# A change to a kernel

A Trainium2 kernel in raw Bass. Each change is traced through the code before it is run; then its result is given, and at the end why.

## The inputs

From the reference program:

~~~python
D_MODEL = 1024
BATCH = 1
SEQ = 512
DEPTH = 2
DEC_BATCH = 8
DEC_SEQ = 8
PAST_LEN = 512
PAGE_SIZE = 128
HEAD_DIM = 64
ROPE_DIM = HEAD_DIM // 4
ROPE_THETA = 500000.0
NSA_HEADS = 8
NSA_KV_HEADS = 2
NSA_GROUP = NSA_HEADS // NSA_KV_HEADS
CMP_BLOCK = 32
CMP_STRIDE = 16
SEL_BLOCK = 64
N_SEL = 8
WINDOW = 512
Q_BLOCK = 128
LRU_WIDTH = D_MODEL // 2
LRU_BLOCKS = 8
LRU_BLOCK_DIM = LRU_WIDTH // LRU_BLOCKS
LRU_C = 8.0
SHORT_CONV = 4
SSD_HEADS = 16
SSD_HEAD_DIM = 64
SSD_INNER = SSD_HEADS * SSD_HEAD_DIM
SSD_GROUPS = 2
SSD_STATE = 128
SSD_CHUNK = 64
SSD_CONV_DIM = SSD_INNER + 2 * SSD_GROUPS * SSD_STATE
GLA_HEADS = 4
GLA_DK = 128
GLA_DV = 128
GLA_RANK = 16
GLA_TAU = 16.0
GLA_CHUNK = 32
D_FF = 2816
FFN_CONV = 3
N_EVEN = (DEPTH + 1) // 2
N_ODD = DEPTH // 2
ALPHA = (2.0 * DEPTH) ** 0.25
BETA = (8.0 * DEPTH) ** -0.25
LN_EPS = 1e-5
NEG = -1e30
EV_Q = NSA_HEADS * HEAD_DIM
EV_KV = 6 * NSA_KV_HEADS * HEAD_DIM
EV_GATE = 3 * NSA_HEADS
EVEN_OUT = EV_Q + LRU_WIDTH
~~~

The reference program's inputs, by name, type and shape:

~~~text
x_prompt: float32 [1, 512, 1024]
x_sample: float32 [8, 8, 1024]
cache_nsa_kv: float32 [1, 40, 128, 4, 2, 64]
cache_nsa_win: float32 [1, 8, 512, 2, 2, 64]
state_lru_h: float32 [1, 8, 512]
state_lru_conv: float32 [1, 8, 3, 512]
state_ssd: float32 [1, 8, 16, 64, 128]
state_ssd_conv: float32 [1, 8, 3, 1536]
state_gla: float32 [1, 8, 4, 128, 128]
state_ffn_conv: float32 [2, 8, 2, 5632]
page_table: int32 [8, 4]
w_in_even: float32 [1, 1024, 2328]
w_out_even: float32 [1, 1024, 1024]
nsa_cmp_w: float32 [1, 32, 2, 2]
lru_conv_w: float32 [1, 4, 512]
lru_conv_b: float32 [1, 512]
lru_w_gates: float32 [1, 2, 8, 64, 64]
lru_b_gates: float32 [1, 2, 512]
lru_lambda: float32 [1, 512]
w_in_odd: float32 [1, 1024, 4640]
w_out_odd: float32 [1, 1536, 1024]
ssd_conv_w: float32 [1, 4, 1536]
ssd_conv_b: float32 [1, 1536]
ssd_dt_bias: float32 [1, 16]
ssd_a_log: float32 [1, 16]
ssd_d: float32 [1, 16]
ssd_norm_w: float32 [1, 1024]
gla_w_alpha: float32 [1, 16, 512]
gla_b_alpha: float32 [1, 512]
gla_norm_w: float32 [1, 128]
ffn_w_up: float32 [2, 1024, 5632]
ffn_conv_w: float32 [2, 3, 5632]
ffn_conv_b: float32 [2, 5632]
ffn_w_down: float32 [2, 2816, 1024]
ln_mix_g: float32 [2, 1024]
ln_mix_b: float32 [2, 1024]
ln_ffn_g: float32 [2, 1024]
ln_ffn_b: float32 [2, 1024]
~~~

## The kernel

This version passes the check below. Parts that the changes do not touch are left out, as marked.

~~~python
from contextlib import ExitStack
import numpy as np
import concourse.bass as bass
from concourse import mybir
F32 = mybir.dt.float32
I32 = mybir.dt.int32
F32R = mybir.dt.float32r
ALU = mybir.AluOpType
ACT = mybir.ActivationFunctionType
AX = mybir.AxisListType.X
P = 128
D = 1024
KD = D // P
TP, NB, TS = 512, 8, 8
NS = NB * TS
T = TP + NS
HT = T // 2
TT = 5
DH = 64
# ... lines 20 to 27 left out
GCH = 32
NH = 16
def tok(tt):
    n = P if tt < 4 else NS
    return slice(P * tt, P * tt + n), n
# ... lines 33 to 89 left out
    c, at, out = constants(), 0, {}
# ... lines 91 to 94 left out
def split_free(ap, **dims):
    names = list(dims)
    return ap.rearrange(f"p ({' '.join(names)}) -> p {' '.join(names)}", **dims)
class Net:
    def __init__(self, nc, ctx, io):
        self.nc, self.ctx, self.io = nc, ctx, io
# ... lines 101 to 103 left out
        self.ps = ctx.enter_context(nc.psum_tensor("ps", [P, 8, 512], F32))
# ... lines 105 to 109 left out
        self.ident = ctx.enter_context(self.buf("ident_t", [P, P]))
    def store(self, eng, dst, src):
        eng.dma_start(dst, src).then_inc(self.stored, 16)
        self.n_stored += 16
    def all_stored(self, eng):
        eng.wait_ge(self.stored, self.n_stored)
    def buf(self, name, shape, dtype=F32):
        self.n_bufs += 1
        return self.nc.sbuf_tensor(f"{name}_{self.n_bufs}", shape, dtype)
    def sem(self, name):
        self.n_sems += 1
        self.live.append(self.nc.alloc_semaphore(name=f"{name}_{self.n_sems}"))
        return self.live[-1]
# ... lines 123 to 130 left out
    def bank(self, b, parts=P):
        return self.ps[0:parts, b, :]
class Chain:
    def __init__(self, eng, sem):
        self.eng, self.sem, self.n = eng, sem, 0
    def __call__(self, ins):
        self.n += 1
        ins.then_inc(self.sem, 1)
        self.eng.wait_ge(self.sem, self.n)
# ... lines 140 to 143 left out
        def _(sp):
            sp.dma_start(net.x[:], net.io["x"]).then_inc(landed, 16)
            sp.dma_start(net.ones[:], net.io["ones"]).then_inc(landed, 16)
            sp.dma_start(net.ident[:], net.io["ident"]).then_inc(landed, 16)
            sp.wait_ge(landed, 48)
def even_project(net, qkv, gates, c):
    nc, io = net.nc, net.io
# ... lines 151 to 157 left out
        exp_done, order = net.sem("exp_done"), net.sem("order")
        with nc.Block() as block:
            @block.sync
            def _(sp):
                for i, n in enumerate(NQ):
                    if i >= 2:
                        sp.wait_ge(prod, TT * (i - 1))
                    sp.dma_start(w[:, i % 2, :, 0:n], io["w_even_tok"][:, :, 512 * i:512 * i + n]).then_inc(w_landed[i % 2], 16)
# ... lines 166 to 217 left out
    nc, io = net.nc, net.io
    turned, copied_q, copied_k = net.sem("turned"), net.sem("copied_q"), net.sem("copied_k")
# ... lines 220 to 246 left out
        def _(act):
            for tt in range(TT):
                cols, m = tok(tt)
                act.wait_ge(turned, tt + 1)
                src = split_free(net.bank((tt % 2) * 2), j=4, n=P)[:, :, 0:m]
                if tt == 4:
                    for j in range(4):
                        act.activation(qTs[:, :, j, :], src[:, j, :].rearrange("p (b t) -> p b t", t=TS), ACT.Copy, scale=DH ** -0.5)
                act.activation(qT[:, :, cols], src, ACT.Copy, scale=DH ** -0.5).then_inc(copied_q, 1)
        @block.vector
        def _(dve):
            for tt in range(TT):
                cols, m = tok(tt)
                dve.wait_ge(turned, tt + 1)
                dve.tensor_copy(kT[:, :, cols], split_free(net.bank((tt % 2) * 2 + 1), j=4, n=P)[:, 0:2, 0:m]).then_inc(copied_k, 1)
def compress_weights(net, wc, wv4, c, ce):
    nc = net.nc
    order = net.sem("order")
# ... lines 265 to 267 left out
        def _(sp):
            sp.dma_start(ce[:], net.io["cmp_w"]).then_inc(landed, 16)
# ... lines 270 to 282 left out
        sb = lambda n, s: st.enter_context(net.buf(n, s))
        ckT, cvd = sb("ckT", [P, 32]), sb("cvd", [P, 2, 4, DH])
        sc, mx, sm, pT = sb("sc", [P, 8, 32]), sb("mx", [P, 8]), sb("sm", [P, 8]), sb("pT", [P, 2, P])
        blocks, order, scored, centred = net.sem("blocks"), net.sem("order"), net.sem("scored"), net.sem("centred")
        exped, probs, turned, turned_in, summed = (net.sem(n) for n in ("exped", "probs", "turned", "turned_in", "summed"))
# ... lines 288 to 316 left out
            def _(act):
                for qt in range(4):
                    act.wait_ge(centred, qt + 1)
                    act.activation(sc[:], sc[:], ACT.Exp).then_inc(exped, 1)
                    act.wait_ge(turned, qt + 1)
                    act.activation(pT[:], net.ps[:, 3, 0:256], ACT.Copy).then_inc(turned_in, 1)
# ... lines 323 to 349 left out
def prompt_attention(net, qkv, gates, qT, kT, on, c):
    nc = net.nc
    units = [(br, qt, j, h) for br in range(2) for qt in range(4) for j in range(4) for h in range(2)]
    N = len(units)
    with ExitStack() as st:
        sb = lambda n, s: st.enter_context(net.buf(n, s))
        probs, pT = sb("probs", [P, 2, 512]), sb("pT", [P, 2, 512])
        nmx, sums, tmp = sb("nmx", [P, 2]), sb("sums", [P, 2, 8]), sb("tmp", [P, 4, 2, DH])
        mx = sb("mxp", [P, 2])
        scored, maxed, exped, turned, turned_in, summed, added, order = (
            net.sem(n) for n in ("scored", "maxed", "exped", "turned", "turned_in", "summed", "added", "order"))
# ... lines 361 to 438 left out
class Steps:
    def __init__(self, sem, names):
        self.sem, self.at = sem, {n: i + 1 for i, n in enumerate(names)}
    def after(self, eng, name):
        eng.wait_ge(self.sem, self.at[name])
    def done(self, ins):
        ins.then_inc(self.sem, 1)
def sample_attention(net, qkv, gates, kT, qTs, wc, cat, c):
    nc, io = net.nc, net.io
# ... lines 448 to 455 left out
    step = Steps(net.sem("steps_done"), names)
    with ExitStack() as st:
        sb = lambda n, s, d=F32: st.enter_context(net.buf(n, s, d))
# ... lines 459 to 468 left out
        ids_landed, past_landed, order = net.sem("ids_landed"), net.sem("past_landed"), net.sem("order")
# ... lines 470 to 607 left out
    turned, copied = net.sem("turned"), net.sem("copied")
    with net.nc.Block() as block:
        @block.tensor
        def _(pe):
            for qt in range(4):
                for j in range(4):
                    mm = pe.transpose(net.ps[:, qt, P * j:P * j + P], on[:, qt, P * j:P * j + P], net.ident[:])
                mm.then_inc(turned, 1)
        @block.scalar
        def _(act):
            for qt in range(4):
                act.wait_ge(turned, qt + 1)
                act.activation(cat[:, 0:4, P * qt:P * qt + P], split_free(net.bank(qt), j=4, n=P), ACT.Copy).then_inc(copied, 1)
def products(net, pe, out_bank, w, x, kt, m=P):
# ... lines 622 to 626 left out
    def __init__(self, net, st, w_dram, n_tiles, kt, slots=3):
        self.net, self.w_dram, self.slots = net, w_dram, slots
        self.per = -(-kt // 8)
# ... lines 630 to 655 left out
        lo, hi = (0, self.slots) if m is None else (self.slots + m * self.per, self.slots + (m + 1) * self.per)
# ... lines 657 to 677 left out
        self.src, self.high, self.low = src, high, low
# ... lines 679 to 687 left out
    def __init__(self, net, st, norm=True):
        self.net, self.norm, self.splits = net, norm, st is not None
# ... lines 690 to 693 left out
        self.x_done, self.order = net.sem("x_done"), net.sem("x_order")
    def on_vector(self, dve):
        net, link = self.net, Chain(dve, self.order)
# ... lines 697 to 709 left out
def both(net, b, m=P):
    return net.ps[0:m, b:b + 2, 0:HT]
def wide(net, b, m=P):
# ... lines 713 to 736 left out
    nc, io = net.nc, net.io
# ... lines 738 to 740 left out
        sb = lambda n, s: st.enter_context(net.buf(n, s))
# ... lines 742 to 752 left out
        (small_landed, copied, conved, gated, gates_out, stepped, gelued, order, act_order, sqrts, tanhs, halo, lam1, lam2, prep) = (
            net.sem(n) for n in ("small_landed", "copied", "conved", "gated", "gates_out", "stepped", "gelued", "order",
                                 "act_order", "sqrts", "tanhs", "halo", "lam1", "lam2", "prep"))
        with nc.Block() as block:
            @block.sync
            def _(sp):
                for dst, name in ((small, "lru_small"), (hist, "lru_hist"), (h0, "lru_h0"), (wg, "lru_wg")):
                    sp.dma_start(dst[:], io[name]).then_inc(small_landed, 16)
                for m in range(8):
                    wt.load(sp, m)
# ... lines 763 to 879 left out
            def _(sp):
                net.store(sp, io["lru_tails"], tails[:])
                net.store(sp, io["lru_hlast"], hlast[:])
                net.all_stored(sp)
# ... lines 884 to 894 left out
    nc, io = net.nc, net.io
    with ExitStack() as st:
        sb = lambda n, s: st.enter_context(net.buf(n, s))
# ... lines 898 to 900 left out
        gb_landed, z_done, order = net.sem("gb_landed"), net.sem("z_done"), net.sem("order")
# ... lines 902 to 904 left out
            def _(sp):
                sp.dma_start(net.gb[:], io[ln_name][layer]).then_inc(gb_landed, 16)
                for i in range(len(wt.chunks)):
                    wt.load(sp, i)
                sp.wait_ge(gb_landed, 16)
# ... lines 910 to 969 left out
def ffn(net, layer):
    nc, io = net.nc, net.io
    CC = conv_cols(3)
    N = CC - 2
    with ExitStack() as st:
        sb = lambda n, s: st.enter_context(net.buf(n, s))
# ... lines 976 to 989 left out
                def _(sp):
                    sp.dma_start(par[:], io["ffn_par"][layer]).then_inc(small_landed, 16)
                    sp.dma_start(tails[:], io["ffn_hist"][layer]).then_inc(small_landed, 16)
                    for m in range(2 * FM):
                        wt.load(sp, m)
# ... lines 995 to 1008 left out
                def _(pe):
                    for m in range(2 * FM):
                        if m >= 4:
                            pe.wait_ge(copied, m - 3)
                        wt.multiply(pe, m, 2 * (m % 4), net.high, net.low, fin.ready)
# ... lines 1014 to 1082 left out
                def _(sp):
                    net.store(sp, io["ffn_tails"][layer], tails[:])
                    net.all_stored(sp)
        project_and_norm(net, io[f"w_down{layer}"], FM, lambda k: gh[:, k, :], lambda k: gl[:, k, :], None, "ln_ffn", layer)
def odd_mixer(net, cat):
    nc, io = net.nc, net.io
    CC = conv_cols(4)
    N = CC - 3
    with ExitStack() as st:
        sb = lambda n, s: st.enter_context(net.buf(n, s))
# ... lines 1093 to 1095 left out
        xbc = sb("xbc", [P, 12, T])
# ... lines 1097 to 1106 left out
def odd_project(net, cpk, small, zt, xbc, dtr, ga, vtok, qk):
    nc, io = net.nc, net.io
    CC = conv_cols(4)
    N = CC - 3
    M = 36
    with ExitStack() as st:
        sb = lambda n, s: st.enter_context(net.buf(n, s))
# ... lines 1114 to 1120 left out
        small_landed, prod, copied, conved, order, halo, silued, v_turned, v_kept = (
            net.sem(n) for n in ("small_landed", "prod", "copied", "conved", "order", "halo", "silued", "v_turned", "v_kept"))
        with nc.Block() as block:
            @block.sync
            def _(sp):
                loads = ((par, "ssd_conv_par"), (hist, "ssd_hist"), (cpk, "odd_consts"), (small, "odd_small"), (w16, "w_odd16"))
                for dst, name in loads:
                    sp.dma_start(dst[:], io[name]).then_inc(small_landed, 16)
                for m in range(M):
                    wt.load(sp, m)
# ... lines 1131 to 1154 left out
            def _(pool):
                pool.wait_ge(small_landed, 80)
                pool.memset(ub[:, :, 0:3], 0.0)
                for m in range(12):
                    if m >= 2:
                        pool.wait_ge(conved, 2 * (m - 1))
                    pool.tensor_copy(conv_parts(ub[:, m % 2, :], 4)[2], hist[:, m]).then_inc(halo, 1)
# ... lines 1162 to 1234 left out
            def _(sp):
                net.store(sp, io["ssd_tails"], tails[:])
                net.all_stored(sp)
def gla(net, c, small, ga, vtok, qk):
    nc, io = net.nc, net.io
    H = 4
    NC = TP // GCH
    b_al = small[:, 36:40]
    with ExitStack() as st:
        sb = lambda n, s: st.enter_context(net.buf(n, s))
        la, cum, ke = sb("la", [P, H, T]), sb("cum", [P, H, T]), sb("ke", [P, H, T])
# ... lines 1246 to 1253 left out
        step = Steps(net.sem("steps_done"), ["alpha", "biased", "abs", "logs", "cum", "exp_up", "q_done", "exp_down",
                                             "k_done", "left", "exp_left", "kd_done", "turned", "kdt_done"])
        small_landed, order, act_order = net.sem("small_landed"), net.sem("order"), net.sem("act_order")
        state_landed = net.sem("state_landed")
# ... lines 1258 to 1261 left out
        with nc.Block() as block:
            @block.sync
            def _(sp):
                sp.dma_start(wa[:], io["w_alpha"]).then_inc(small_landed, 16)
                sp.dma_start(ss[:], io["gla_s0"]).then_inc(state_landed, 16)
                sp.wait_ge(state_landed, 16)
            @block.tensor
            def _(pe):
# ... lines 1270 to 1275 left out
                for tt in range(TT):
                    cols, m = tok(tt)
# ... lines 1278 to 1281 left out
            def _(act):
                step.after(act, "alpha")
                for h in range(H):
                    ins = act.activation(halves(la[:, h, :]), both(net, 2 * h), ACT.Identity, bias=b_al[:, h:h + 1])
# ... lines 1286 to 1299 left out
                for tt in range(TT):
                    _, m = tok(tt)
                    ins = act.activation(kdt[0:m, tt, :], net.ps[0:m, tt, :], ACT.Copy)
                step.done(ins)
            @block.vector
            def _(dve):
# ... lines 1306 to 1310 left out
                for h in range(H):
                    ins = dve.tensor_tensor_scan(cum[:, h, :], c["gla_keep"], la[:, h, :], 0.0, ALU.mult, ALU.add)
# ... lines 1313 to 1318 left out
                for (x, e, y, n, w) in zip(chunks(cum), ends(cum), chunks(la), (NC, NB), (GCH, TS)):
                    for h in range(H):
                        ins = dve.tensor_tensor(y[:, h], e[:, h, :, None].broadcast_to([P, n, w]), x[:, h], ALU.subtract)
# ... lines 1322 to 1324 left out
        scored, masked, o_done, o_kept, inter_done, kv_done, stepped, kdm_done, kv_used = (
            net.sem(n) for n in ("scored", "masked", "o_done", "o_kept", "inter_done", "kv_done", "stepped", "kdm_done", "kv_used"))
        zeroed, squared, normed, root, rms_used, order, made = (net.sem(n) for n in ("zeroed", "squared", "normed", "root", "rms_used", "order", "made"))
        A, O, KV = (0, 1), (2, 3), (4, 5)
        with nc.Block() as block:
            @block.tensor
            def _(pe):
                pe.wait_ge(zeroed, 1)
                n = 0
                for tt in range(TT):
                    cols, m = tok(tt)
                    if tt >= 2:
                        pe.wait_ge(masked, tt - 1)
# ... lines 1338 to 1340 left out
                    pe.wait_ge(masked, tt + 1)
# ... lines 1342 to 1346 left out
                    for ch in range(4 if tt < 4 else NB):
                        lo, w = (GCH * ch, GCH) if tt < 4 else (TS * ch, TS)
                        if n >= 2:
                            pe.wait_ge(kv_used, n - 1)
                        if tt == 4:
                            pe.wait_ge(kdm_done, ch + 1)
                        for h in range(H):
                            if tt < 4:
                                lhs, rhs = kdt[lo:lo + w, tt, P * h:P * h + P], vtok[lo:lo + w, tt, P * h:P * h + P]
                            else:
                                lhs, rhs = kdm[:, ch % 2, P * h:P * h + P], vtok[0:NS, 4, P * h:P * h + P]
                            mm = pe.matmul(net.ps[:, KV[n % 2], P * h:P * h + P], lhs, rhs, start=True, stop=True)
                        mm.then_inc(kv_done, 1)
                        if tt < 4:
                            pe.wait_ge(kv_used, n)
# ... lines 1362 to 1375 left out
            def _(act):
                for tt in range(TT):
                    cols, m = tok(tt)
                    act.wait_ge(inter_done, 4 * (tt + 1) if tt < 4 else 16 + NB)
                    act.activation(o[:, :, cols], split_free(net.bank(O[tt % 2]), h=H, n=P)[:, :, 0:m], ACT.Copy).then_inc(o_kept, 1)
                act.wait_ge(o_kept, TT)
                for h in range(H):
                    act.activation(ke[:, h, :], o[:, h, :], ACT.Square).then_inc(squared, 1)
                for h in range(H):
                    act.wait_ge(rms_used, h + 1)
                    act.activation(cum[:, h, :], cum[:, h, :], ACT.Sqrt).then_inc(root, 1)
            @block.gpsimd
            def _(pool):
                for b in range(NB):
                    if b >= 2:
                        pool.wait_ge(kv_done, 16 + b - 1)
                    pool.tensor_scalar(kdm[:, b % 2, :], kdt[0:NS, 4, :], c["of_b"][0:NS, b:b + 1], 1.0, ALU.mult, ALU.mult).then_inc(kdm_done, 1)
            @block.vector
            def _(dve):
                link = Chain(dve, order)
                dve.memset(sp_[:], 0.0).then_inc(zeroed, 1)
                n = 0
                for tt in range(TT):
                    cols, m = tok(tt)
                    mask = (c["upto_g"] if tt < 4 else c["upto_s"])[0:m, None, 0:m].broadcast_to([m, H, m])
                    dve.wait_ge(scored, tt + 1)
                    dve.tensor_tensor(att[0:m, tt % 2, :, 0:m], split_free(net.ps[0:m, A[tt % 2], :], h=H, n=P)[:, :, 0:m], mask, ALU.mult).then_inc(masked, 1)
                    for ch in range(4 if tt < 4 else NB):
                        dve.wait_ge(kv_done, n + 1)
                        dve.wait_ge(inter_done, n + 1)
                        if n == 0:
                            dve.wait_ge(zeroed, 1)
                        elif tt < 4:
                            dve.wait_ge(kv_used, n)
                        for h in range(H):
                            s = sp_[:, h, :] if tt < 4 else ss[:, ch, h, :]
                            ins = dve.scalar_tensor_tensor(s, s, dec[:, h, n:n + 1], net.ps[:, KV[n % 2], P * h:P * h + P], ALU.mult, ALU.add)
                        ins.then_inc(kv_used, 1)
                        n += 1
                dve.wait_ge(squared, H)
                for h in range(H):
                    dve.wait_ge(normed, h + 1)
                    dve.tensor_scalar(halves(cum[:, h, :]), both(net, 6 if h % 2 else 0), 1.0 / P, EPS, ALU.mult, ALU.add).then_inc(rms_used, 1)
                for h in range(H):
                    dve.wait_ge(root, h + 1)
                    link(dve.reciprocal(cum[:, h, :], cum[:, h, :]))
                    link(dve.scalar_tensor_tensor(gg[:, h, :], gg[:, h, :], small[:, 35:36], o[:, h, :], ALU.mult, ALU.mult))
                    link(dve.tensor_tensor(gg[:, h, :], gg[:, h, :], cum[:, h, :], ALU.mult))
            @block.sync
            def _(sp):
                sp.wait_ge(kv_used, 16 + NB)
# ... lines 1427 to 1451 stand in the diff
                sp.dma_start(hs_s[:], io["ssd_h0"]).then_inc(state_landed, 16)
                sp.wait_ge(state_landed, 16)
            @block.vector
            def _(dve):
                link = Chain(dve, order)
                link(dve.tensor_scalar(dtr[:], dtr[:], small[0:NH, 0:1], None, ALU.add))
                step.done(dve.scalar_tensor_tensor(e[:], dtr[:], -1.0, dtr[:], ALU.mult, ALU.max))
                step.after(dve, "e_done")
                log1p(dve, link, e[:], w[:], w2[:], dt[:])
                link(dve.scalar_tensor_tensor(dt[:], dtr[:], 0.0, dt[:], ALU.max, ALU.add))
                link(dve.tensor_scalar(w[:], dt[:], na[:], -1.0, ALU.mult, ALU.mult))
                link(dve.tensor_tensor_scan(cum[:], c["ssd_keep"][0:NH, :], w[:], 0.0, ALU.mult, ALU.add))
                link(dve.tensor_copy(al[:, 0:NC], cum[:, SCH - 1:TP:SCH]))
                link(dve.tensor_copy(al[:, NC:], cum[:, TP + TS - 1:T:TS]))
                dve.tensor_tensor(w2[:, 0:TP].rearrange("p (c n) -> p c n", n=SCH), al[:, 0:NC, None].broadcast_to([NH, NC, SCH]),
# ... lines 1467 to 1479 stand in the diff
                step.after(act, "biased")
                step.done(act.activation(e[:], e[:], ACT.Exp, scale=-1.0))
                step.after(act, "left")
                step.done(act.activation(w2[:], w2[:], ACT.Exp))
                step.after(act, "DL_sum")
                step.done(act.activation(DL[:].rearrange("p h c -> p (h c)"), net.ps[:, 0, 0:192], ACT.Exp))
                for j in range(8):
                    step.after(act, (j, "EA_sum"))
                    step.done(act.activation(halves(EA[:, j, :]), both(net, 2 + 2 * (j % 2)), ACT.Exp))
            @block.tensor
            def _(pe):
                step.after(pe, "diag_done")
                step.done(pe.matmul(net.ps[:, 0, 0:192], net.ones[0:NH, :], diag[:].rearrange("p h c -> p (h c)"), start=True, stop=True))
# ... lines 1493 to 1630 stand in the diff
            def _(dve):
                link = Chain(dve, order)
                for j in range(8):
                    link(dve.scalar_tensor_tensor(cat[:, j, :], xbc[:, j, :], small[:, 2 + j:3 + j], cat[:, j, :], ALU.mult, ALU.add))
                    dve.tensor_tensor(cat[:, j, :], cat[:, j, :], zt[:, j, :], ALU.mult).then_inc(gated, 1)
                dve.wait_ge(summed, 8)
                r = xbc[:, 0, :]
                dve.tensor_scalar(halves(r), both(net, 0), 1.0 / 1024, EPS, ALU.mult, ALU.add).then_inc(root, 1)
                dve.wait_ge(root, 2)
# ... lines 1640 to 1643 left out
            def _(act):
                for j in range(8):
                    act.wait_ge(gated, j + 1)
                    act.activation(zt[:, j, :], cat[:, j, :], ACT.Square).then_inc(squared, 1)
                act.wait_ge(root, 1)
                act.activation(xbc[:, 0, :], xbc[:, 0, :], ACT.Sqrt).then_inc(root, 1)
            @block.tensor
            def _(pe):
                for j in range(8):
                    pe.wait_ge(squared, j + 1)
                    for a in range(2):
                        mm = pe.matmul(net.ps[:, a, 0:HT], net.ones[:], zt[:, j, HT * a:HT * a + HT], start=(j == 0), stop=(j == 7), skip_group_check=True)
                    mm.then_inc(summed, 1)
# ... lines 1657 to 1659 left out
        sb = lambda n, s: st.enter_context(net.buf(n, s))
# ... lines 1661 to 1665 left out
            def _(sp):
                sp.dma_start(cpk[:], net.io["even_consts"]).then_inc(landed, 16)
                sp.wait_ge(landed, 16)
# ... lines 1669 to 1685 left out
        def _(dve):
            fin.on_vector(dve)
        @block.sync
        def _(sp):
            for k in range(KD):
                sp.wait_ge(fin.x_done, k + 1)
                net.store(sp, net.io["y"][:, k, :], net.x[:, k, :])
            net.all_stored(sp)
# ... lines 1694 to 1700 left out
        net = Net(nc, ctx, io)
# ... lines 1702 to 1785 left out
def undo(r):
    y = r["y"].transpose(2, 1, 0).reshape(T, D)
    back = lambda a: np.moveaxis(a, (0, 1), (-1, -2)).reshape(a.shape[2:] + (-1,))
    lt, lh, st = r["lru_tails"], r["lru_hlast"], r["ssd_tails"]
    sp = lambda a, n: a[:, :, n:].reshape(P, a.shape[1], NB, n)
# ... lines 1791 to 1797 left out
    hp, hs = r["ssd_s_p"], r["ssd_s_s"]
# ... lines 1799 to 1814 left out
    io = {}
    for name, a in arrays.items():
        io[name] = nc.dram_tensor(f"in_{name}", a.shape, mybir.dt.from_np(a.dtype), kind="ExternalInput").ap()
    for name, shape in OUTS.items():
        io[name] = nc.dram_tensor(f"out_{name}", shape, F32, kind="ExternalOutput").ap()
# ... lines 1820 to 1823 left out
~~~

## The check

Each version is built for the chip and then run in the instruction-level simulator with its race detector on. The run must end, and the outputs must be finite and agree with the reference within bounds. A version can fail by a data race, a semaphore race, a deadlock, NaN or inf, wrong values, a read of memory that it has not written, or a refusal by the build. The simulator fills memory that was never written with NaN and refuses most reads of bytes that still belong to an earlier tile. The race detector takes semaphore waits and drains, with what follows from them, as order. Queue order serves between TensorE's matmuls and transposes, except in the row-tile case below; on another engine it does not order a compute instruction's write after an earlier compute instruction's read, whatever the distance. It also counts as data races, when nothing orders them, two engines on one PSUM bank and 32-partition quadrant, reads included; two matmuls from different row tiles of one tiling mode into one bank and quadrant; and two Pool instructions in which different Q7 cores both read or both write the same 16 partitions, the cores being counted from each operand's start partition. A wait on an engine's compute instruction covers its earlier compute instructions. Most reads of SBUF or PSUM bytes last written under another tensor's name are refused, padding included.

## Change 1, to the kernel above

~~~diff
--- before.py
+++ after.py
@@ -1427,25 +1427,252 @@
                 net.store(sp, io["gla_s_p"], sp_[:])
                 net.store(sp, io["gla_s_s"], ss[:])
                 net.all_stored(sp)
+def ssd_chunks(net, c, xbc, cum, per, DL, hs_p, hs_s, cat):
+    nc, io = net.nc, net.io
+    TILE = [4, 0, 1, 2, 3]
+    SLOTS = 4 * TT
+    XS, BCB, D, Y, OFF, KV = 0, 2, (3, 4), 5, 7, (1, 6)
+    kv_at = {s: [] for s in range(SLOTS)}
+    kv_no, n_kv = {}, 0
+    for s in range(4, SLOTS):
+        n, q = divmod(s, 4)
+        for key in ([("p", n, q - 2)] if q >= 2 else []) + [("s", (s - 4) // 2, s % 2)]:
+            kv_at[s].append((n_kv, key))
+            kv_no[key] = n_kv
+            n_kv += 1
+    with ExitStack() as st:
+        sb = lambda n, s: st.enter_context(net.buf(n, s))
+        xdt, xdd, xdd_s = sb("xdt", [P, 2, 1024]), sb("xdd", [P, 2, 1024]), sb("xdd_s", [NS, 1024])
+        bt, cbm, btm = sb("bt", [P, 2, 2, P]), sb("cbm", [P, 2, 2, P]), sb("btm", [NS, NB, 2, P])
+        L = sb("L", [P, 3, 4, P])
+        (zeroed, order, decays, clamped, exped, mixed, y_done, y_summed, off_done, xs_turned, xdt_done, xdd_done, bcb_done,
+         b_kept, cb_kept, btm_done, hp_decayed, hs_decayed, kv_done, kv_used) = (net.sem(n) for n in (
+             "zeroed", "order", "decays", "clamped", "exped", "mixed", "y_done", "y_summed", "off_done", "xs_turned", "xdt_done",
+             "xdd_done", "bcb_done", "b_kept", "cb_kept", "btm_done", "hp_decayed", "hs_decayed", "kv_done", "kv_used"))
+        with nc.Block() as block:
+            @block.tensor
+            def _(pe):
+                def sum_decays(s):
+                    n, q = divmod(s, 4)
+                    cols, m = tok(TILE[n])
+                    if s >= 2:
+                        pe.wait_ge(clamped, s - 1)
+                    for i in range(4):
+                        mm = pe.matmul(net.ps[0:m, D[s % 2], P * i:P * i + m], split_free(c["one_head"], h=NH, n=P)[0:NH, 4 * q + i, 0:m],
+                                       cum[:, cols], start=True, stop=True)
+                    mm.then_inc(decays, 1)
+                def turn_xs(n, g):
+                    cols, m = tok(TILE[n])
+                    if n or g:
+                        pe.wait_ge(xdt_done, 2 * n + g)
+                    for i in range(4):
+                        mm = pe.transpose(net.ps[0:m, XS, P * i:P * i + P], xbc[:, 4 * g + i, cols], net.ident[:])
+                    mm.then_inc(xs_turned, 1)
+                def turn_b(n):
+                    cols, m = tok(TILE[n])
+                    if n:
+                        pe.wait_ge(b_kept, n)
+                        pe.wait_ge(cb_kept, n)
+                    for g in range(2):
+                        pe.transpose(net.ps[0:m, BCB, P * g:P * g + P], xbc[:, 8 + g, cols], net.ident[:])
+                    for g in range(2):
+                        mm = pe.matmul(net.ps[0:m, BCB, 256 + P * g:256 + P * g + m], xbc[:, 8 + g, cols], xbc[:, 10 + g, cols], start=True, stop=True)
+                    mm.then_inc(bcb_done, 1)
+                def from_state(n, g):
+                    cols, m = tok(TILE[n])
+                    pe.wait_ge(y_summed, 2 * n + g)
+                    if n > 1:
+                        pe.wait_ge(kv_used, kv_no["p", n - 1, g] + 1)
+                    else:
+                        pe.wait_ge(zeroed, 1)
+                    for j in range(4):
+                        f = 512 * g + P * j
+                        mm = pe.matmul(net.ps[:, OFF, P * j:P * j + P], hs_p[:, f:f + P], xbc[:, 10 + g, cols], start=True, stop=True)
+                    mm.then_inc(off_done, 1)
+                def new_state(no, key):
+                    kind, i, g = key
+                    if no >= 2:
+                        pe.wait_ge(kv_used, no - 1)
+                    if kind == "p":
+                        pe.wait_ge(b_kept, i + 1)
+                        pe.wait_ge(xdd_done, 2 * i + g + 1)
+                        lhs, rhs = bt[:, i % 2, g, :], xdd[:, i % 2, 512 * g:512 * g + 512]
+                    else:
+                        pe.wait_ge(btm_done, i + 1)
+                        pe.wait_ge(xdd_done, 2)
+                        lhs, rhs = btm[:, i, g, :], xdd_s[:, 512 * g:512 * g + 512]
+                    pe.matmul(net.ps[:, KV[no % 2], :], lhs, rhs, start=True, stop=True).then_inc(kv_done, 1)
+                sum_decays(0)
+                turn_xs(0, 0)
+                turn_b(0)
+                turn_xs(0, 1)
+                for s in range(SLOTS):
+                    n, q = divmod(s, 4)
+                    g = q // 2
+                    cols, m = tok(TILE[n])
+                    if s + 1 < SLOTS:
+                        sum_decays(s + 1)
+                    if n + 1 < TT:
+                        if q == 1:
+                            turn_b(n + 1)
+                        elif q in (0, 2):
+                            turn_xs(n + 1, g)
+                    if n and q % 2:
+                        from_state(n, g)
+                    if q % 2 == 0 and 2 * n + g:
+                        pe.wait_ge(y_summed, 2 * n + g)
+                    pe.wait_ge(mixed, s + 1)
+                    for i in range(4):
+                        hd = 4 * q + i
+                        lo, at = 64 * (hd % 2), P * (hd % 8 // 2)
+                        mm = pe.matmul(net.ps[lo:lo + 64, Y, at:at + m], xdt[0:m, n % 2, 64 * hd:64 * hd + 64], L[0:m, s % 3, i, 0:m], start=True, stop=True)
+                    mm.then_inc(y_done, 1)
+                    for no, key in kv_at[s]:
+                        new_state(no, key)
+            @block.scalar
+            def _(act):
+                def keep_b(n):
+                    _, m = tok(TILE[n])
+                    act.wait_ge(bcb_done, n + 1)
+                    if n == 2:
+                        act.wait_ge(btm_done, NB)
+                    elif n > 2:
+                        act.wait_ge(kv_done, kv_no["p", n - 2, 1] + 1)
+                    act.activation(bt[0:m, n % 2, :, :], split_free(net.ps[0:m, BCB, 0:256], g=2, n=P), ACT.Copy).then_inc(b_kept, 1)
+                keep_b(0)
+                for s in range(SLOTS):
+                    n, q = divmod(s, 4)
+                    _, m = tok(TILE[n])
+                    act.wait_ge(clamped, s + 1)
+                    act.activation(L[0:m, s % 3, :, 0:m], L[0:m, s % 3, :, 0:m], ACT.Exp).then_inc(exped, 1)
+                    if q == 2 and n + 1 < TT:
+                        keep_b(n + 1)
+            @block.gpsimd
+            def _(pool):
+                def leave(n, g):
+                    _, m = tok(TILE[n])
+                    dst = xdd[0:m, n % 2] if n else xdd_s
+                    pool.wait_ge(xdt_done, 2 * n + g + 1)
+                    if n > 2:
+                        pool.wait_ge(kv_done, kv_no["p", n - 2, g] + 1)
+                    pool.tensor_tensor(split_free(dst[:, 512 * g:512 * g + 512], h=8, n=64), split_free(xdt[0:m, n % 2, 512 * g:512 * g + 512], h=8, n=64),
+                                       per[0:m, TILE[n], 2, 8 * g:8 * g + 8, None].broadcast_to([m, 8, 64]), ALU.mult).then_inc(xdd_done, 1)
+                def decay(s, hs, at, heads):
+                    hs = split_free(hs, h=heads, n=64)
+                    return pool.tensor_tensor(hs, hs, DL[:, s:s + heads, at:at + 1].broadcast_to([P, heads, 64]), ALU.mult)
+                leave(0, 0)
+                leave(0, 1)
+                pool.wait_ge(b_kept, 1)
+                for b in range(NB):
+                    pool.tensor_scalar(btm[:, b].rearrange("p g n -> p (g n)"), bt[0:NS, 0].rearrange("p g n -> p (g n)"), c["of_b"][0:NS, b:b + 1], 1.0,
+                                       ALU.mult, ALU.mult).then_inc(btm_done, 1)
+                b = 0
+                for s in range(SLOTS):
+                    n, q = divmod(s, 4)
+                    if q % 2:
+                        if n:
+                            pool.wait_ge(off_done, 2 * (n - 1) + q // 2 + 1)
+                            decay(8 * (q // 2), hs_p[:, 512 * (q // 2):512 * (q // 2) + 512], TILE[n], 8).then_inc(hp_decayed, 1)
+                        if n + 1 < TT:
+                            leave(n + 1, q // 2)
+                    if b < NB and (s in (1, 2) or (n and q % 2 == 0)):
+                        decay(0, hs_s[:, b, :], 4 + b, NH).then_inc(hs_decayed, 1)
+                        b += 1
+            @block.vector
+            def _(dve):
+                link = Chain(dve, order)
+                def clamp(s):
+                    n, q = divmod(s, 4)
+                    _, m = tok(TILE[n])
+                    dve.wait_ge(decays, s + 1)
+                    if s >= 3:
+                        dve.wait_ge(y_done, s - 2)
+                    for i in range(4):
+                        ins = dve.tensor_scalar(L[0:m, s % 3, i, 0:m], net.ps[0:m, D[s % 2], P * i:P * i + m],
+                                                per[0:m, TILE[n], 0, 4 * q + i:4 * q + i + 1], 0.0, ALU.subtract, ALU.min)
+                    ins.then_inc(clamped, 1)
+                def scale_xs(n, g):
+                    _, m = tok(TILE[n])
+                    dve.wait_ge(xs_turned, 2 * n + g + 1)
+                    if n > 1:
+                        dve.wait_ge(y_done, 4 * (n - 1))
+                    if n > 1:
+                        dve.wait_ge(xdd_done, 2 * (n - 1))
+                    dve.tensor_tensor(split_free(xdt[0:m, n % 2, 512 * g:512 * g + 512], h=8, n=64), split_free(net.ps[0:m, XS, :], h=8, n=64),
+                                      per[0:m, TILE[n], 1, 8 * g:8 * g + 8, None].broadcast_to([m, 8, 64]), ALU.mult).then_inc(xdt_done, 1)
+                def mask_cb(n):
+                    _, m = tok(TILE[n])
+                    mask = (c["upto"] if n else c["upto_s"])[0:m, None, 0:m].broadcast_to([m, 2, m])
+                    dve.wait_ge(b_kept, n + 1)
+                    dve.tensor_tensor(cbm[0:m, n % 2, :, 0:m], split_free(net.ps[0:m, BCB, 256:512], g=2, n=P)[:, :, 0:m], mask, ALU.mult).then_inc(cb_kept, 1)
+                def sum_y(n, g):
+                    cols, m = tok(TILE[n])
+                    y = split_free(net.bank(Y), j=4, n=P)[:, :, 0:m]
+                    out = cat[:, 4 * g:4 * g + 4, cols]
+                    if n:
+                        dve.wait_ge(off_done, 2 * (n - 1) + g + 1)
+                        link(dve.tensor_tensor(out, split_free(net.bank(OFF), j=4, n=P), out, ALU.mult))
+                    dve.wait_ge(y_done, 4 * n + 2 * g + 2)
+                    dve.tensor_tensor(out, y, out, ALU.add).then_inc(y_summed, 1)
+                def add_states(s):
+                    for no, (kind, i, g) in kv_at[s]:
+                        if kind == "p":
+                            dve.wait_ge(hp_decayed, 2 * (i - 1) + g + 1)
+                            h = hs_p[:, 512 * g:512 * g + 512]
+                        else:
+                            dve.wait_ge(hs_decayed, i + 1)
+                            h = hs_s[:, i, 512 * g:512 * g + 512]
+                        dve.wait_ge(kv_done, no + 1)
+                        dve.tensor_tensor(h, h, net.ps[:, KV[no % 2], :], ALU.add).then_inc(kv_used, 1)
+                dve.memset(hs_p[:], 0.0).then_inc(zeroed, 1)
+                clamp(0)
+                scale_xs(0, 0)
+                mask_cb(0)
+                scale_xs(0, 1)
+                for s in range(SLOTS):
+                    n, q = divmod(s, 4)
+                    _, m = tok(TILE[n])
+                    if s and q % 2 == 0:
+                        sum_y(*divmod(s // 2 - 1, 2))
+                    if s:
+                        add_states(s - 1)
+                    if s + 1 < SLOTS:
+                        clamp(s + 1)
+                    dve.wait_ge(exped, s + 1)
+                    dve.wait_ge(cb_kept, n + 1)
+                    l = L[0:m, s % 3, :, 0:m]
+                    dve.tensor_tensor(l, l, cbm[0:m, n % 2, q // 2:q // 2 + 1, 0:m].broadcast_to([m, 4, m]), ALU.mult).then_inc(mixed, 1)
+                    if n + 1 < TT:
+                        if q == 2:
+                            mask_cb(n + 1)
+                        elif q % 2:
+                            scale_xs(n + 1, q // 2)
+                sum_y(TT - 1, 1)
+                add_states(SLOTS - 1)
+            @block.sync
+            def _(sp):
+                sp.wait_ge(kv_used, n_kv)
+                net.store(sp, io["ssd_s_p"], hs_p[:])
+                net.store(sp, io["ssd_s_s"], hs_s[:])
+                net.all_stored(sp)
 def ssd(net, c, small, zt, xbc, dtr, cat):
     nc, io = net.nc, net.io
     NC = 4
     with ExitStack() as st:
         sb = lambda n, s: st.enter_context(net.buf(n, s))
-        dt, cum, dtd, w, w2, e = (sb(n, [NH, T]) for n in ("dt", "cumA", "dtd", "w", "w2", "e"))
-        na, al, diag = sb("na", [NH, 1]), sb("al", [NH, NC + NB]), sb("diag", [NH, NH, NC + NB])
+        cum = sb("cumA", [NH, T])
         DL = sb("DL", [P, NH, NC + NB])
         per = sb("per_tok", [P, TT, 3, NH])
-        EA = sb("EA", [P, 8, T])
+        EA = cat[:, 0:8, :]
         hs_p, hs_s = sb("hs_p", [P, 1024]), sb("hs_s", [P, NB, 1024])
-        xdt, xdd, bt = sb("xdt", [P, 1024]), sb("xdd", [P, 1024]), sb("bt", [P, 2, P])
-        btm = sb("btm", [NS, 2, 2, P])
-        L = sb("L", [P, 2, 4, P])
-        tmp = sb("tmp", [P, 4, P])
+        prep = st.enter_context(ExitStack())
+        ps_ = lambda n, s: prep.enter_context(net.buf(n, s))
+        dt, w, w2, e = (ps_(n, [NH, T]) for n in ("dt", "w", "w2", "e"))
+        na, al, diag = ps_("na", [NH, 1]), ps_("al", [NH, NC + NB]), ps_("diag", [NH, NH, NC + NB])
         names = ["biased", "e_done", "left", "exp_left", "diag_done", "DL_sum", "DL_done", "turned", "per_done"]
         names += [(j, n) for j in range(8) for n in ("EA_sum", "EA_done")]
         step = Steps(net.sem("steps_done"), names)
-        order, act_order, state_landed = net.sem("order"), net.sem("act_order"), net.sem("state_landed")
+        order, act_order, state_landed, off_s_done = net.sem("order"), net.sem("act_order"), net.sem("state_landed"), net.sem("off_s_done")
         with nc.Block() as block:
             @block.sync
             def _(sp):
@@ -1467,13 +1694,15 @@
                                   cum[:, 0:TP].rearrange("p (c n) -> p c n", n=SCH), ALU.subtract)
                 step.done(dve.tensor_tensor(tok3(w2[:]), al[:, NC:, None].broadcast_to([NH, NB, TS]), tok3(cum[:]), ALU.subtract))
                 step.after(dve, "exp_left")
-                dve.tensor_tensor(dtd[:], dt[:], w2[:], ALU.mult)
                 step.done(dve.tensor_tensor(diag[:], net.ident[0:NH, 0:NH, None].broadcast_to([NH, NH, NC + NB]),
                                             al[:, None, :].broadcast_to([NH, NH, NC + NB]), ALU.mult))
                 step.after(dve, "turned")
                 v = split_free(net.ps[:, 1, 0:240], t=TT, q=3, h=NH)
                 dve.tensor_copy(per[:, 0:4], v[:, 0:4])
                 step.done(dve.tensor_copy(per[0:NS, 4], v[0:NS, 4]))
+                step.after(dve, (7, "EA_done"))
+                dve.wait_ge(off_s_done, 1)
+                dve.tensor_tensor(EA[:, :, TP:T], split_free(net.bank(7), j=8, n=NS), EA[:, :, TP:T], ALU.mult)
             @block.scalar
             def _(act):
                 act.activation(na[:], small[0:NH, 1:2], ACT.Exp)
@@ -1493,138 +1722,21 @@
                 step.after(pe, "DL_done")
                 for tt in range(TT):
                     cols, m = tok(tt)
-                    for i, src in enumerate((cum, dt, dtd)):
+                    for i, src in enumerate((cum, dt, w2)):
                         mm = pe.transpose(net.ps[0:m, 1, 48 * tt + 16 * i:48 * tt + 16 * i + 16], src[:, cols], net.ident[0:NH, 0:NH])
                 step.done(mm)
+                pe.wait_ge(state_landed, 16)
                 for j in range(8):
                     step.after(pe, "per_done" if j == 0 else (j - 1, "EA_done"))
                     lhs, b = split_free(c["two_heads"], j=8, n=P)[0:NH, j, :], 2 + 2 * (j % 2)
                     pe.matmul(net.ps[:, b, 0:HT], lhs, cum[:, 0:HT], start=True, stop=True)
                     step.done(pe.matmul(net.ps[:, b + 1, 0:HT], lhs, cum[:, HT:T], start=True, stop=True))
-        names = []
-        for tt in range(TT):
-            names += [(tt, n) for n in ("turned", "scaled", "b_kept", "cb", "cb_masked")]
-            for g in range(2):
-                for u in range(2):
-                    names += [(tt, g, u, n) for n in ("decays", "clamped", "exp", "mixed", "y")]
-                names += [(tt, g, "off"), (tt, g, "y_sum")]
-            for g in range(2):
-                names += [(tt, g, n) for n in ("kv", "state")] if tt < 4 else []
-        for b in range(NB):
-            names += [(4, "b", b, "masked")]
-            for g in range(2):
-                names += [(4, "b", b, g, "kv"), (4, "b", b, g, "state")]
-        step2 = Steps(net.sem("steps_done"), names)
-        zeroed, order = net.sem("zeroed"), net.sem("order")
-        with nc.Block() as block:
-            @block.tensor
-            def _(pe):
-                pe.wait_ge(zeroed, 1)
-                for tt in range(TT):
-                    cols, m = tok(tt)
-                    if tt:
-                        step2.after(pe, (tt - 1, 1, "state"))
-                    for i in range(10):
-                        mm = pe.transpose(net.ps[0:m, i // 4, (i % 4) * P:(i % 4) * P + P], xbc[:, i, cols], net.ident[:])
-                    step2.done(mm)
-                    step2.after(pe, (tt, "b_kept"))
-                    for g in range(2):
-                        mm = pe.matmul(net.ps[0:m, 3, P * g:P * g + m], xbc[:, 8 + g, cols], xbc[:, 10 + g, cols], start=True, stop=True)
-                    step2.done(mm)
-                    for g in range(2):
-                        for u in range(2):
-                            step2.after(pe, (tt, "cb_masked") if (g, u) == (0, 0) else ((tt, 0, "y_sum") if u == 0 else (tt, g, 0, "y")))
-                            for i in range(4):
-                                hd = 8 * g + 4 * u + i
-                                mm = pe.matmul(net.ps[0:m, 4, P * i:P * i + m], split_free(c["one_head"], h=NH, n=P)[0:NH, hd, 0:m], cum[:, cols],
-                                               start=True, stop=True)
-                            step2.done(mm)
-                            step2.after(pe, (tt, g, u, "mixed"))
-                            for i in range(4):
-                                hd = 4 * u + i
-                                lo = 64 * (hd % 2)
-                                mm = pe.matmul(net.ps[lo:lo + 64, 6, P * (hd // 2):P * (hd // 2) + m], xdt[0:m, 512 * g + 64 * hd:512 * g + 64 * hd + 64],
-                                               L[0:m, 1, i, 0:m], start=True, stop=True)
-                            step2.done(mm)
-                        for j in range(4):
-                            f = 512 * g + P * j
-                            if tt < 4:
-                                mm = pe.matmul(net.ps[:, 7, P * j:P * j + P], hs_p[:, f:f + P], xbc[:, 10 + g, cols], start=True, stop=True)
-                            else:
-                                for b in range(NB):
-                                    mm = pe.matmul(net.ps[:, 7, P * j + TS * b:P * j + TS * b + TS], hs_s[:, b, f:f + P],
-                                                   xbc[:, 10 + g, TP + TS * b:TP + TS * b + TS], start=True, stop=True)
-                        step2.done(mm)
-                    if tt < 4:
-                        for g in range(2):
-                            step2.after(pe, (tt, 1, "y_sum") if g == 0 else (tt, 0, "state"))
-                            step2.done(pe.matmul(net.ps[:, g, :], bt[0:m, g, :], xdd[0:m, 512 * g:512 * g + 512], start=True, stop=True))
-                for b in range(NB):
-                    for g in range(2):
-                        step2.after(pe, (4, "b", b, "masked") if g == 0 else (4, "b", b, 0, "state"))
-                        step2.done(pe.matmul(net.ps[:, g, :], btm[:, b % 2, g, :], xdd[0:NS, 512 * g:512 * g + 512], start=True, stop=True))
-            @block.scalar
-            def _(act):
-                for tt in range(TT):
-                    cols, m = tok(tt)
-                    step2.after(act, (tt, "scaled"))
-                    step2.done(act.activation(bt[0:m, :, :], split_free(net.ps[0:m, 2, 0:256], g=2, n=P), ACT.Copy))
-                    for g in range(2):
-                        for u in range(2):
-                            step2.after(act, (tt, g, u, "clamped"))
-                            step2.done(act.activation(L[0:m, 0, :, 0:m], L[0:m, 0, :, 0:m], ACT.Exp))
-            @block.vector
-            def _(dve):
-                link = Chain(dve, order)
-                dve.memset(hs_p[:], 0.0).then_inc(zeroed, 1)
-                for tt in range(TT):
-                    cols, m = tok(tt)
-                    step2.after(dve, (tt, "turned"))
-                    for g in range(2):
-                        x = split_free(net.ps[0:m, g, :], h=8, n=64)
-                        for q, dst in ((1, xdt), (2, xdd)):
-                            ins = dve.tensor_tensor(split_free(dst[0:m, 512 * g:512 * g + 512], h=8, n=64), x,
-                                                    per[0:m, tt, q, 8 * g:8 * g + 8, None].broadcast_to([m, 8, 64]), ALU.mult)
-                    step2.done(ins)
-                    step2.after(dve, (tt, "cb"))
-                    cb = split_free(net.ps[0:m, 3, 0:256], g=2, n=P)[:, :, 0:m]
-                    mask = (c["upto"] if tt < 4 else c["upto_s"])[0:m, None, 0:m].broadcast_to([m, 2, m])
-                    step2.done(dve.tensor_tensor(cb, cb, mask, ALU.mult))
-                    for g in range(2):
-                        for u in range(2):
-                            step2.after(dve, (tt, g, u, "decays"))
-                            a0 = 8 * g + 4 * u
-                            d = split_free(net.ps[0:m, 4, :], h=4, n=P)[:, :, 0:m]
-                            link(dve.tensor_tensor(L[0:m, 0, :, 0:m], d, per[0:m, tt, 0, a0:a0 + 4, None].broadcast_to([m, 4, m]), ALU.subtract))
-                            step2.done(dve.tensor_scalar(L[0:m, 0, :, 0:m], L[0:m, 0, :, 0:m], 0.0, None, ALU.min))
-                            step2.after(dve, (tt, g, u, "exp"))
-                            step2.done(dve.tensor_tensor(L[0:m, 1, :, 0:m], L[0:m, 0, :, 0:m], cb[:, g:g + 1, :].broadcast_to([m, 4, m]), ALU.mult))
-                        step2.after(dve, (tt, g, "off"))
-                        link(dve.tensor_tensor(tmp[:, :, 0:m], split_free(net.bank(7), j=4, n=P)[:, :, 0:m], EA[:, 4 * g:4 * g + 4, cols], ALU.mult))
-                        step2.done(dve.tensor_tensor(cat[:, 4 * g:4 * g + 4, cols], split_free(net.bank(6), j=4, n=P)[:, :, 0:m], tmp[:, :, 0:m], ALU.add))
-                    if tt < 4:
-                        for g in range(2):
-                            step2.after(dve, (tt, g, "kv"))
-                            s = split_free(hs_p[:, 512 * g:512 * g + 512], h=8, n=64)
-                            link(dve.tensor_tensor(s, s, DL[:, 8 * g:8 * g + 8, tt:tt + 1].broadcast_to([P, 8, 64]), ALU.mult))
-                            step2.done(dve.tensor_tensor(hs_p[:, 512 * g:512 * g + 512], hs_p[:, 512 * g:512 * g + 512], net.ps[:, g, :], ALU.add))
-                step2.after(dve, (4, 1, "y_sum"))
-                for b in range(NB):
-                    if b:
-                        step2.after(dve, (4, "b", b - 1, 1, "state"))
-                    step2.done(dve.tensor_scalar(btm[:, b % 2], bt[0:NS], c["of_b"][0:NS, b:b + 1], None, ALU.mult))
-                    for g in range(2):
-                        step2.after(dve, (4, "b", b, g, "kv"))
-                        f = slice(512 * g, 512 * g + 512)
-                        s = split_free(hs_s[:, b, f], h=8, n=64)
-                        link(dve.tensor_tensor(s, s, DL[:, 8 * g:8 * g + 8, 4 + b:5 + b].broadcast_to([P, 8, 64]), ALU.mult))
-                        step2.done(dve.tensor_tensor(hs_s[:, b, f], hs_s[:, b, f], net.ps[:, g, :], ALU.add))
-            @block.sync
-            def _(sp):
-                step2.after(sp, (4, "b", NB - 1, 1, "state"))
-                net.store(sp, io["ssd_s_p"], hs_p[:])
-                net.store(sp, io["ssd_s_s"], hs_s[:])
-                net.all_stored(sp)
+                    for b in range(NB):
+                        mm = pe.matmul(net.ps[:, 7, NS * j + TS * b:NS * j + TS * b + TS], hs_s[:, b, P * j:P * j + P],
+                                       xbc[:, 10 + j // 4, TP + TS * b:TP + TS * b + TS], start=True, stop=True)
+                mm.then_inc(off_s_done, 1)
+        prep.close()
+        ssd_chunks(net, c, xbc, cum, per, DL, hs_p, hs_s, cat)
         gated, squared, summed, root, order = (net.sem(n) for n in ("gated", "squared", "summed", "root", "order"))
         with nc.Block() as block:
             @block.vector
~~~

### Trace

1. The hunks in order.
   - New `ssd_chunks`: tile order `TILE = [4,0,1,2,3]`, 20 slots. Banks: XS 0, KV 1/6, BCB 2, D 3/4, Y 5, OFF 7. New buffers `xdt, xdd, xdd_s, bt, cbm, btm, L` and 20 semaphores.
   - `ssd` allocations: `EA` becomes `cat[:, 0:8, :]`, `dtd` and `tmp` go, and `dt, w, w2, e, na, al, diag` move to `prep`.
   - Prep DVE: the `dtd` product goes; a product of bank 7 and `EA[:, :, TP:T]` is added.
   - Prep PE: transposes `w2` in place of `dtd`, waits `state_landed`, writes bank 7, increments `off_s_done`.
   - The old `step2` block goes; `prep.close()` and the call come in.

2. Space. The old buffers sum to 89076 B per partition. The new ones that stay sum to 40896 B (`cum` 2304, `DL` 768, `per` 960, `hs_p` 4096, `hs_s` 32768). On top come 10036 B of prep or 38912 B of chunk buffers, so the peak is 79808 B, which is smaller. `prep` is the last thing entered in `st`, so its closing is in stack order.

3. Is the new `w2` column right? Old `xdd` was x·dt·exp(left). Now `leave` multiplies `xdt` (x·dt) by `per[..., 2, ...]`, which holds `w2` after its Exp. PE transposes it after `DL_done`; that step follows `diag_done`, which DVE issues after `exp_left`. Same value, ordered.

4. Bank 7 in the prep block. PE waits `state_landed` 16 before reading `hs_s`; the last matmul increments `off_s_done`. Columns `NS*j + TS*b` reach 7·64+56+8 = 512, one bank. State columns `P*j` with `xbc[:, 10 + j//4]` equal the old `512g+P*j` with `10+g`. DVE waits `(7, "EA_done")` and `off_s_done`, then takes one PSUM and one SBUF input. Later readers of `cat` sit in another Block, as the old readers of `EA` did with no semaphore of their own on the last `EA_done`. The unchanged code thus already needs the Block boundary for this ordering.

5. Can `EA` inside `cat` be overwritten too soon? `sum_y(n, g)` writes only `cat[:, 4g:4g+4, cols]` of its tile, after consuming it: for n ≥ 1 `link(... OFF ... out, mult)` and then `out = y + out`; for n = 0 the product was made in prep. Each cell is used once.

6. `kv_at` by hand. s=4: no 0; s=5: no 1; s=6: no 2 = p(1,0), no 3; s=7: no 4 = p(1,1), no 5; s=8, 9: no 6, 7; finally s=18: 20 = p(4,0), 21; s=19: 22 = p(4,1), 23. So `n_kv` = 24: eight prompt updates and sixteen sample ones, all b and g covered.

7. D and L. `sum_decays(s)` waits `clamped >= s-1`, so clamp s-2 has read that bank. `clamp(s)` waits `y_done >= s-2`, so product s-3 has read the L slot. ACT waits `clamped`, DVE waits `exped`, PE waits `mixed`. Writes and reads share `0:m`, so the 64-wide first tile exposes no unwritten bytes.

8. `xdt`. At s=0 PE's `turn_xs(1,0)` waits `xdt_done >= 2` before the first Y product. For tile 4 no further `turn_xs` comes, so the last such wait is `xdt_done >= 9`. Is group 1 of tile 4 read unordered? `scale_xs(4,1)` stands on DVE at s=15, ahead of `mixed` 17, which PE awaits at s=16; a wait on a compute instruction covers earlier compute instructions of that engine. Closed. Rewriting: `scale_xs(n)` waits `y_done >= 4(n-1)` and `xdd_done >= 2(n-1)`, so both readers of tile n-2 are finished.

9. Banks 0 and 2. `turn_xs` waits every earlier `xdt_done`. `turn_b(n)` waits `b_kept` n and `cb_kept` n; `mask_cb` waits `b_kept`, so ACT and DVE never read bank 2 together. Does `cbm` have an unordered rewrite on DVE? `mask_cb(n+1)` comes after `sum_y(n,0)` awaited `y_done` 4n+2, behind PE's wait for `mixed` of tile n-1. Ordered.

10. `bt`, `btm`, `xdd`. `keep_b(2)` rewrites slot 0 after `btm_done` 8; `keep_b(3)` waits `kv_done >= 5`, past p(1,1). Tile 0 fills `xdd_s`, so `leave(2)` is the first user of `xdd` slot 0; `leave(3,0)` waits `kv_done >= 3`, past p(1,0). Pool operands are all in SBUF and start at partition 0.

11. State recurrence. `from_state(1, g)` waits `zeroed`; `from_state(2,0)` waits `kv_used >= 3`. Pool decays `hs_p` only after `off_done >= 2(n-1)+g+1`, so PE has read the undecayed state. DVE adds after `hp_decayed` and `kv_done`. `DL` index `TILE[n]` is 0..3 for prompt tiles and `4+b` for samples, as before. `hs_s` was read by PE in the earlier Block.

12. Y, OFF and KV banks. Even q awaits `y_summed >= 2n+g`; `sum_y` awaits `y_done >= 4n+2g+2`. `from_state` also waits `y_summed >= 2n+g`, which covers the earlier OFF read. `new_state(no)` waits `kv_used >= no-1`, so its bank was drained. All stationary and moving operands start at row 0, so no two row tiles meet in a bank.

13. Deadlock, at the tightest places.
    - s=2: PE waits `y_summed` 1; DVE's `sum_y(0,0)` needs only `y_done` 2.
    - s=6: no 3 needs `kv_used` 2. DVE at s=6 needs `y_done` 6 and `off_done` 1, both from PE by s=5, and then adds no 1.
    - s=7: `from_state(1,1)` needs `y_summed` 3 from DVE's s=6. No 5 needs `kv_used` 4, which DVE adds at s=7 after Pool's `hp_decayed` 1 (its s=5) and `hs_decayed` 2 (its s=2).
    - DVE at s=8 then needs `hp_decayed` 2, from Pool's s=7 after `off_done` 2.
    - Pool's `leave(2,0)` needs `xdt_done` 5, given at DVE s=5.
    - s=19: no 23 needs `kv_used` 22, given at DVE s=19 before it awaits anything of PE's later work. `sp` then gets 24.
    
    No cycle appears.

14. Semaphores: each of the 20 is incremented by one engine in program order, so no count can be met by another increment. How many semaphores remain live elsewhere lies in left-out lines; the addition is modest.

15. Weighing: no fault was found. The riskiest new access is the last tile's read of `xdt` group 1 without its own wait, closed by `dve.tensor_tensor(l, l, ...).then_inc(mixed, 1)` following `scale_xs(4,1)` on DVE. The forecast is that the version passes.

Verdict before the run: it passes the check (chance of passing: 86 in 100).

### Result

The version passed the check.

## Why change 1 passed

A near version failed with a data race:

~~~text
PsumBankConflict: PSUM bank conflict (core 0): Activation READ(ps) and the earlier DVE READ(ps) both use PSUM bank 2, partitions 0-31, and nothing orders them: the earlier instruction is DVE instruction #1205 and engine Activation is only synchronized with DVE instructions through #1198.
Prior Instruction I-14054 : DVE TensorTensor wait:S[bcb_done_167]>=1 out=[dt.float32@cbm_141_set:[[512, 64], [128, 2], [1, 64]]] in=[dt.float32@ps_set+1280:[[4096, 64], [128, 2], [1, 64]], dt.float32@odd_consts_97_set+1280:[[4552, 64], [0, 2], [1, 64]]] op=AluOpType.mult  update:S[cb_kept_169]++1
[cut]
~~~

From that version to this one:

~~~diff
--- before.py
+++ after.py
@@ -1604,5 +1604,5 @@
                     _, m = tok(TILE[n])
                     mask = (c["upto"] if n else c["upto_s"])[0:m, None, 0:m].broadcast_to([m, 2, m])
-                    dve.wait_ge(bcb_done, n + 1)
+                    dve.wait_ge(b_kept, n + 1)
                     dve.tensor_tensor(cbm[0:m, n % 2, :, 0:m], split_free(net.ps[0:m, BCB, 256:512], g=2, n=P)[:, :, 0:m], mask, ALU.mult).then_inc(cb_kept, 1)
                 def sum_y(n, g):
~~~

The riskiest place is PSUM bank 2 (`BCB`). PE fills it with both the turned B and the CB product, and one increment of `bcb_done` marks both as written. ACT's `keep_b` reads columns 0 to 255 and DVE's `mask_cb` reads columns 256 to 511. Different columns do not help: by the check's stated rule, two engines on one bank and 32-partition quadrant conflict, reads included.

In the near version `mask_cb` waited on `dve.wait_ge(bcb_done, n + 1)`, the same event `keep_b` waits for. Its message names an Activation read and a DVE read of bank 2. The printed DVE instruction is the `cbm` multiply, with `S[bcb_done_167]>=1`, so n = 0. The Activation instruction is cut; likely it is `keep_b(0)`, since `keep_b(1)` needs `bcb_done` 2, which PE gives only after `cb_kept` 1.

The passing line is `dve.wait_ge(b_kept, n + 1)`, so DVE reads after ACT has finished. In the other direction `turn_b` waits `pe.wait_ge(b_kept, n)` and `pe.wait_ge(cb_kept, n)`, which keeps the next fill, and hence the next `keep_b`, behind both readers.

The Trainium skill's PSUM page reports that colliding ScalarE and VectorE reads raise `PSUM_COLLISION` and mostly return wrong data. Neither version's chip behaviour is shown here (not run).

The trace in hindsight. The forecast was right. Step 9 decided it: it names `mask_cb` waiting `b_kept` as what keeps ACT and DVE from reading bank 2 together, the very line the near version lacked. Step 15 instead ranked the read of `xdt` group 1 as the riskiest access; its closing there agrees with the code. The byte sums, the 24 `kv_at` entries, the 20 semaphores and the waits of step 13 recount correctly. Step 14 left the number of live semaphores to unprinted lines and called the addition modest; the pass settles that this version builds, along with space and deadlock in the simulator. The reliance on a Block boundary in step 4 rested on the code before the change, whose readers of `EA` this diff removes, and the pass agrees with it.

To carry over. When one matmul group fills a PSUM bank that two engines then read in one 32-partition quadrant, check that what the second reader waits for also covers the first reader's read rather than only the fill, even where their columns are disjoint.
